# A change to a kernel

A Trainium2 kernel in raw Bass. Each change is traced through the code before it is run; then its result is given, and at the end why.

## The inputs

From the reference program:

~~~python
D_MODEL = 2048
BATCH = 1
SEQ = 256
DEPTH = 1
CHUNK = 64
HEAD_DIM = 64
A_Q_HEADS = D_MODEL // 2 // HEAD_DIM
A_KV_HEADS = A_Q_HEADS // 8
A_GROUP = A_Q_HEADS // A_KV_HEADS
A_WINDOW = 128
A_WINDOW_CHUNKS = A_WINDOW // CHUNK
B_HEADS = D_MODEL // 2 // HEAD_DIM
B_LEFT_CHUNKS = 8
B_REL_CLIP = 256
T5_BUCKETS = 32
T5_MAX_DIST = 128
D_FF = -(-8 * D_MODEL // (3 * 256)) * 256
A_QW = A_Q_HEADS * HEAD_DIM
A_KVW = A_KV_HEADS * HEAD_DIM
B_W = B_HEADS * HEAD_DIM
IN_COLS = A_QW + 2 * A_KVW + 3 * B_W + 2 * D_MODEL
EPS = 1e-6
NEG = -1e30
kernel_name = 'hybrid_swa_sink_chunk_relbias_block'
_drawn_inputs = setup_inputs
def setup_inputs(seed: int = 0) -> dict:
    key = jax.random.key(seed)
    ks = jax.random.split(key, 17)
    def nrm(k, shape, scale):
        return jax.random.normal(k, shape, jnp.float32) * scale
    return {
        'x': nrm(ks[0], (BATCH, SEQ, D_MODEL), 1.0),
        'norm_mix_g': 1.0 + nrm(ks[1], (DEPTH, D_MODEL), 0.02),
        'w_in': nrm(ks[2], (DEPTH, D_MODEL, IN_COLS), D_MODEL ** -0.5),
        'q_norm_a': 1.0 + nrm(ks[3], (DEPTH, HEAD_DIM), 0.02),
        'k_norm_a': 1.0 + nrm(ks[4], (DEPTH, HEAD_DIM), 0.02),
        'sink_a': nrm(ks[5], (DEPTH, A_Q_HEADS), 1.0),
        't5_bias': nrm(ks[6], (T5_BUCKETS, A_Q_HEADS), 0.3),
        'q_norm_b': 1.0 + nrm(ks[7], (DEPTH, HEAD_DIM), 0.02),
        'k_norm_b': 1.0 + nrm(ks[8], (DEPTH, HEAD_DIM), 0.02),
        'rel_bias_b': nrm(ks[9], (DEPTH, B_HEADS, 2 * B_REL_CLIP + 1), 0.3),
        'w_branch_a': nrm(ks[10], (DEPTH, A_QW, D_MODEL), A_QW ** -0.5),
        'w_branch_b': nrm(ks[11], (DEPTH, B_W, D_MODEL), B_W ** -0.5),
        'w_out': nrm(ks[12], (DEPTH, D_MODEL, D_MODEL), D_MODEL ** -0.5),
        'norm_ffn_g': 1.0 + nrm(ks[13], (DEPTH, D_MODEL), 0.02),
        'w_ffn_gate': nrm(ks[14], (DEPTH, D_MODEL, D_FF), D_MODEL ** -0.5),
        'w_ffn_up': nrm(ks[15], (DEPTH, D_MODEL, D_FF), D_MODEL ** -0.5),
        'w_ffn_down': nrm(ks[16], (DEPTH, D_FF, D_MODEL), D_FF ** -0.5),
    }
def setup_inputs(seed=0):
    import zlib
    import numpy as np
    out = dict(_drawn_inputs(seed))
    spreads = {}
    factors = {'norm_mix_g': 8.0,
     'q_norm_a': 8.0,
     'k_norm_a': 8.0,
     'sink_a': 8.0,
     'q_norm_b': 8.0,
     'k_norm_b': 8.0,
     'norm_ffn_g': 3.788}
    for name, (base, spread) in spreads.items():
        noise = np.random.default_rng([zlib.crc32(name.encode()), seed]).standard_normal(out[name].shape)
        drawn = base * np.exp(spread * noise) if base else spread * noise
        out[name] = __import__('jax').numpy.asarray(drawn.astype(out[name].dtype))
    for name, factor in factors.items():
        out[name] = (out[name] * factor).astype(out[name].dtype)
    return out
~~~

## The kernel

This version passes the check below. Parts that the changes do not touch are left out, as marked.

~~~python
from contextlib import ExitStack
import numpy as np
import concourse.bass as bass
from concourse import mybir
F32 = mybir.dt.float32
F32R = mybir.dt.float32r
ACT = mybir.ActivationFunctionType
ALU = mybir.AluOpType
AX = mybir.AxisListType
P = 128
COLS = 512
GROUP = COLS // P
HD = 64
PIECE_KT = 2
CHUNK_KT = 4
RAW_SLOTS = 4
SPLIT_SLOTS = 4
BIAS_SLOTS = 4
FF_BLOCKS = 4
DMA_RING = 2048
UNIT_KT = 4
UNIT = UNIT_KT * COLS
HI_SLOTS = 4
LO_SLOTS = 3
QUAD_SLOTS = 6
Q_STEPS = 48
B_STEPS = 24
B_QUADS = 5
EPS = 1e-6
NEG = -1e30
# ... lines 31 to 37 stand in the diff
    def __init__(self, kind, n, weight, row0, col0, cols, kts, lhs, kt0, pair):
        self.kind = kind
        self.n = n
        self.first = n == 0
        self.weight, self.row0, self.col0, self.cols = weight, row0, col0, cols
        self.kts, self.pieces = kts, kts // PIECE_KT
        self.lhs, self.kt0 = lhs, kt0
        self.pair = pair
        self.piece0 = 0
        self.chunk0 = 0
        self.set = None
        self.slot = 0
        self.done = 0
        self.prev = self.before = None
def plan(d, qa, kva, qb):
    kt = d // P
    kb = qa // P
    jobs = []
    turn = [0]
    def job(kind, n, weight, row0, col0, cols, kts, lhs, kt0, pair=None):
        if pair is None:
            pair = turn[0]
            turn[0] ^= 1
        jobs.append(Job(kind, n, weight, row0, col0, cols, kts, lhs, kt0, pair))
        return jobs[-1]
    b0 = qa + 2 * kva
    ga0 = b0 + 3 * qb
    job("qk", 0, "w_in", 0, 0, COLS, kt, "x", 0)
    job("kv", 0, "w_in", 0, qa, 2 * kva, kt, "x", 0)
    front = len(jobs)
    for n in range(2, d // COLS):
        job("ga", n, "w_in", 0, ga0 + n * COLS, COLS, kt, "x", 0, 0)
    for n in range(2):
        job("gb", n, "w_in", 0, ga0 + d + n * COLS, COLS, kt, "x", 0, 0)
    after = len(jobs)
# ... lines 73 to 95 left out
        j.before = last_of.get(j.pair)
# ... lines 97 to 258 left out
        if loads[i].name == "N3" and loads[i + 1].name == "22":
            loads[i], loads[i + 1] = loads[i + 1], loads[i]
    def last_use(load):
        p = load.panel
        return {"11": lambda: p.unit["M4"].index - 0.5, "12": lambda: p.unit["M7"].index,
                "22": lambda: p.index("M3", "M7"), "21": lambda: p.unit["M4"].index}.get(
                    load.name, lambda: p.unit[load.name].index)()
    for load in loads:
        slot = min(range(slots), key=lambda i: first_free[i] if held[i] is None else last_use(held[i]))
        load.slot = slot
        if held[slot] is not None:
            load.freed = ("sum", held[slot].panel) if held[slot].name == "11" else ("lo", last_use(held[slot]))
        held[slot] = load
        count[slot] += 1
        load.panel.slot[load.name] = slot
        load.panel.landed[load.name] = 16 * count[slot]
    freed = [("sum", load.panel) if load.name == "11" else ("lo", last_use(load)) for load in held]
    return loads, freed
def bucket_runs(buckets=32, max_dist=128):
    rel = np.arange(REL) - ORIGIN
    nb = buckets // 2
    exact = nb // 2
    n = np.abs(rel)
    large = exact + (np.log(np.maximum(n, 1) / exact) / np.log(max_dist / exact) * (nb - exact)).astype(np.int32)
    bucket = ((rel > 0) * nb + np.where(n < exact, n, np.minimum(large, nb - 1))).tolist()
    rising = [ORIGIN + 1, exact - 1, nb + 1, exact - 1]
    runs, i = [], 0
    while i < REL:
        if i == rising[0]:
            runs.append(tuple(rising))
            i += rising[1]
            continue
        count = next((c for c in range(1, REL - i) if bucket[i + c] != bucket[i]), REL - i)
        runs.append((i, count, bucket[i], 1))
# ... lines 293 to 299 stand in the diff
    NB = D // COLS
    QA, QB = w_branch_a.shape[1], w_branch_b.shape[1]
    KVA = (w_in.shape[2] - QA - 3 * QB - 2 * D) // 2
    HA = QA // HD
    KVH = KVA // HD
    PAIRS = QA // P
    NATT = 2 * PAIRS
    NH = COLS // HD
    NG = 2 * KT + 4
    HP = P // 2
    assert T == 2 and KVA == P and QA == QB and t5_heads.shape[0] == HA and S == 4 * HD
    jobs, after_branch = plan(D, QA, KVA, QB)
    PIECES = jobs[-1].piece0 + jobs[-1].pieces
    Q0 = jobs[2].piece0 - Q_STEPS
    HALVES = ((("qk", 1), ("qk", 2)), (("qk", 3), ("qk", 4)), (("qk", 5), ("v", 1)),
              (("ga", 0), ("ga", 1)))
    first_v, heads = plan_heads(KT, HALVES, Q0)
    q_units = [u for panel in heads for u in panel.order]
    q_loads, q_freed = plan_loads(q_units, [2 * RAW_SLOTS + 2 * slot + 2 for slot in range(RAW_SLOTS)] + [0, 1])
    last_q_slots = dict(zip(q_units[-10:], ((2, 2), (1, 0), (0, 1), (2, 2), (1, 0), (0, 1), (2, 2), (1, 0), (0, 1), (2, 2))))
    q_hi_free, q_lo_free = plan_splits(q_units, 0, Q0, 0, q_units[-8:], None, last_q_slots)
    B0 = after_branch.piece0 - B_STEPS
    gates, branches = plan_branch(KT, QA // P, B0, len(heads))
    b_units = [u for panel in branches for u in panel.order]
    b_loads, b_freed = plan_loads(b_units, [B0 - 2 * RAW_SLOTS + 2 * slot + 2 for slot in range(RAW_SLOTS)] + [B0 + 1])
    last_slots = dict(zip(b_units[-4:], ((3, 1), (2, 0), (0, 2), (3, 0))))
    b_hi_free, b_lo_free = plan_splits(b_units, B0, B0, B0 + 4, (), B0 + 4, last_slots)
    third_out, outs = plan_out(KT, len(heads) + len(branches), PIECES)
    last_out, panels = plan_panels(KT, w_ffn_gate.shape[2] // COLS, NB, PIECES + len(outs.order), outs.n + 1)
    units = outs.order + [u for panel in panels for u in panel.order]
    loads, _ = plan_loads(units, [PIECES - 2 * RAW_SLOTS + 2 * slot + 2 for slot in range(RAW_SLOTS)] + [0, 1])
    H_SETS = 1 + max(j.set for j in jobs if j.set is not None)
    SETS = H_SETS + NB
    last_bb = jobs[-1]
    plan_splits(units, PIECES, PIECES, None, own={outs.order[0]: (HI_SLOTS, LO_SLOTS), outs.order[1]: (HI_SLOTS + 1, LO_SLOTS + 1)},
                spare=after_branch.piece0)
    assert PIECES % SPLIT_SLOTS == 0 and jobs[2].piece0 % SPLIT_SLOTS == 0 and B0 % SPLIT_SLOTS == 0
    weights = {"w_in": w_in, "w_branch_a": w_branch_a, "w_branch_b": w_branch_b, "w_out": w_out,
               "w_ffn_gate": w_ffn_gate, "w_ffn_up": w_ffn_up, "w_ffn_down": w_ffn_down}
    ATT_PIECE0 = next(j.piece0 for j in jobs if j.kind == "ga")
    with ExitStack() as ctx:
        top = [nc.sbuf_base + (-nc.sbuf_base) % 64]
        def take(nbytes):
            offset = top[0]
            top[0] += nbytes + (-nbytes) % 32
            return offset
        def at(name, shape, dt, offset):
            return nc.alloc_sbuf_tensor_at(name, shape, dt, offset=offset)
        def sb(name, shape, dt=F32):
            return at(name, shape, dt, take(int(np.prod(shape[1:])) * 4))
        def sem(name):
            return ctx.enter_context(nc.semaphore(name))
        o_raw = take(RAW_SLOTS * CHUNK_KT * COLS * 4)
        raw = at("raw", [P, RAW_SLOTS, CHUNK_KT * COLS], F32, o_raw)
        o_oT_hi = take(KT * S * 4)
        oT_hi = at("oT_hi", [P, KT, S], F32R, o_oT_hi)
        o_w_hi = take(SPLIT_SLOTS * PIECE_KT * COLS * 4)
        w_hi = at("w_hi", [P, SPLIT_SLOTS, PIECE_KT * COLS], F32R, o_w_hi)
        o_oT_lo = take(KT * S * 4)
        oT_lo = at("oT_lo", [P, KT, S], F32R, o_oT_lo)
        o_w_lo = take(SPLIT_SLOTS * PIECE_KT * COLS * 4)
        w_lo = at("w_lo", [P, SPLIT_SLOTS, PIECE_KT * COLS], F32R, o_w_lo)
        quad = [at(f"quad{i}", [P, UNIT], F32, o_raw + i * UNIT * 4) for i in range(QUAD_SLOTS - 1)]
        quad.append(at(f"quad{QUAD_SLOTS - 1}", [P, UNIT], F32, o_oT_lo))
        u_hi = [at(f"u_hi{i}", [P, UNIT], F32R, o_w_hi + (i - 1) * UNIT * 4) for i in range(HI_SLOTS - 1)]
        u_lo = [at(f"u_lo{i}", [P, UNIT], F32R, o_w_lo + (i - 1) * UNIT * 4) for i in range(LO_SLOTS)]
        assert o_raw + (QUAD_SLOTS - 1) * UNIT * 4 <= o_w_hi - UNIT * 4 and o_oT_lo + UNIT * 4 <= o_w_lo - UNIT * 4
        o_xT_hi = take(KT * S * 4)
        o_xT_lo = take(KT * S * 4)
        xT_hi = at("xT_hi", [P, KT, S], F32R, o_xT_hi)
        xT_lo = at("xT_lo", [P, KT, S], F32R, o_xT_lo)
# ... lines 371 to 386 stand in the diff
        os_lo = at("os_lo", [P, 4, COLS], F32R, o_att + 4 * COLS * 4)
        o_sums = at("o_sums", [P, 4, COLS], F32, o_att + 4 * COLS * 4)
        o_blocks = at("o_blocks", [P, 4, COLS], F32, o_att)
        b_quad = quad[0:RAW_SLOTS] + [at(f"quad_b{RAW_SLOTS}", [P, UNIT], F32, o_att + 2 * UNIT * 4)]
        u_lo_b = at("u_lo_b", [P, UNIT], F32R, o_att + 3 * UNIT * 4)
        o_v = take(T * (QB + KVA) * 4)
        v_b = at("v_b", [P, T, QB], F32, o_v)
        v_a = at("v_a", [P, T, KVA], F32, o_v + T * QB * 4)
        t5_sb = at("t5_sb", [HA, t5_heads.shape[1]], F32, o_v)
        table_sb = at("table_sb", [HA, REL], F32, o_v + t5_heads.shape[1] * 4)
        o_bias = take(BIAS_SLOTS * 2 * 2 * P * 4)
        bias = at("bias", [P, BIAS_SLOTS, 2, 2 * P], F32, o_bias)
        bias_hi = at("bias_hi", [P, UNIT], F32R, o_bias)
        still = at("still", [P, P], F32, o_bias)
        u_hi_b = at("u_hi_b", [P, UNIT], F32R, o_v + UNIT * 4)
        h = at("h", [P, T, D], F32, o_v)
        fs_hi = at("fs_hi", [P, 4, COLS], F32R, o_v)
        fs_lo = at("fs_lo", [P, 4, COLS], F32R, o_v + 4 * COLS * 4)
        fs = at("fs", [P, 4, COLS], F32, o_v + 4 * COLS * 4)
        o_gate = take(T * D * 4)
        gate_a = [at(f"gate_a{n}", [P, T, COLS], F32, o_gate + place * T * COLS * 4) for n, place in enumerate((1, 0, 2, 3))]
        ms_lo = at("ms_lo", [P, 4, COLS], F32R, o_gate)
        ms = at("ms", [P, 4, COLS], F32, o_gate)
        xs_hi = at("xs_hi", [P, 4, COLS], F32R, o_gate)
        xs_lo = at("xs_lo", [P, 4, COLS], F32R, o_gate + 4 * COLS * 4)
        xs = at("xs", [P, 4, COLS], F32, o_gate + 4 * COLS * 4)
        part = at("part", [P, T, 2 * COLS], F32, o_gate)
        o_stage = take(4 * 2 * 3 * P * 4)
        prob = at("prob", [P, 2, 2, 3 * P], F32, o_stage)
        probT = at("probT", [P, 2, 2, 3 * P], F32, o_stage + 2 * 2 * 3 * P * 4)
        side_a = at("side_a", [P, T, COLS], F32, o_stage)
        side_b = at("side_b", [P, T, COLS], F32, o_stage + T * COLS * 4)
        staged = at("staged", [P, T, COLS], F32, o_stage + 2 * T * COLS * 4)
        evac = at("evac", [P, T, COLS], F32, o_stage)
        u_hi_stage = at("u_hi_stage", [P, UNIT], F32R, o_stage)
        b_m5 = at("b_m5", [P, GROUP, P], F32, o_stage + UNIT * 4)[:]
        u_hi.append(at(f"u_hi{HI_SLOTS - 1}", [P, UNIT], F32R, o_stage + T * COLS * 4))
        o_ms_hi = take(4 * COLS * 4)
        ms_hi = at("ms_hi", [P, 4, COLS], F32R, o_ms_hi)
# ... lines 426 to 434 stand in the diff
        x_rs = sb("x_rs", [P, T])
        h_ss = sb("h_ss", [P, T, NB])
        h_sum = sb("h_sum", [P, T])
        h_ms = sb("h_ms", [P, T])
        h_warm = sb("h_warm", [P, NB])
        h_rs = sb("h_rs", [P, T])
        q_ss = sb("q_ss", [P, T * NH])
        q_ms = sb("q_ms", [P, T * NH])
        q_rs = sb("q_rs", [P, T * NH])
        top_logit = sb("top_logit", [P, 2, 4])
        minus_top = sb("minus_top", [P, 2, 4])
        row_sum = sb("row_sum", [P, 2, 4])
        sink_gap = sb("sink_gap", [P, 2, 4])
        sink_exp = sb("sink_exp", [P, 2, 4])
        denom = sb("denom", [P, 2, 4])
        inv = sb("inv", [P, 2, 4])
        assert top[0] <= nc.sbuf_usable_end
        table = nc.dram_tensor("bias_table_a", [HA, REL], F32, kind="Internal").ap()
        bank = [ctx.enter_context(nc.psum_tensor(f"bank{i}", [P, COLS], F32)) for i in range(8)]
        S_BANK, T_BANK = 4, 6
        first_x_landed = sem("first_x_landed")
        half_w_landed = [sem(f"half_w_landed{i}") for i in range(FINE_PIECES)]
        half_hi_ready = sem("half_hi_ready")
        half_x_hi_ready = sem("half_x_hi_ready")
        half_xT_ready = sem("half_xT_ready")
        first_landed = [sem(f"first_landed{i}") for i in range(KT // PIECE_KT)]
        landed = [sem(f"landed{i}") for i in range(RAW_SLOTS)]
        early_hi_ready = sem("early_hi_ready")
        early_lo_ready = sem("early_lo_ready")
        hi_ready = sem("hi_ready")
        lo_ready = sem("lo_ready")
# ... lines 466 to 472 stand in the diff
        h_landed = sem("h_landed")
        ident_ready = sem("ident_ready")
        masks_ready = sem("masks_ready")
        gq_ready = sem("gq_ready")
        table_made = sem("table_made")
        still_ready = sem("still_ready")
        pool_step = sem("pool_step")
        dve_step = sem("dve_step")
        x_ss_ready = sem("x_ss_ready")
        x_rs_ready = sem("x_rs_ready")
        h_ss_ready = sem("h_ss_ready")
        h_sum_ready = sem("h_sum_ready")
        h_rs_ready = sem("h_rs_ready")
        x_hi_ready = sem("x_hi_ready")
        scaled_ready = sem("scaled_ready")
        scaled_hi = sem("scaled_hi")
        xT_ready = sem("xT_ready")
        heads_ready = sem("heads_ready")
        q_ss_ready = sem("q_ss_ready")
        q_rs_ready = sem("q_rs_ready")
        heads_normed = sem("heads_normed")
        turned = sem("turned")
        qk_ready = sem("qk_ready")
        v_ready = sem("v_ready")
        scores_ready = sem("scores_ready")
        scores_read = sem("scores_read")
        top_ready = sem("top_ready")
        exp_ready = sem("exp_ready")
        prob_ready = sem("prob_ready")
        prob_turned = sem("prob_turned")
        probT_ready0 = sem("probT_ready0")
        probT_ready1 = sem("probT_ready1")
        o_summed = sem("o_summed")
        o_hi = sem("o_hi")
# ... lines 507 to 619 left out
        def e_bank(panel):
            return bank[3 if panel.kind == "ba" else 3 + 2 * (bank_turn(panel) % 2)]
        x_view = x[0].rearrange("(t p) d -> p t d", p=P)
        block = ctx.enter_context(nc.Block())
        @block.sync
        def _(sp):
            out_view = out[0].rearrange("(t p) d -> p t d", p=P)
            def quad_freed(freed):
                if freed[0] == "sum":
                    sp.wait_ge(sum_ready, sums(freed[1], "Z"))
                else:
                    sp.wait_ge(lo_ready, freed[1] + 1)
            def load_chunk(j, q):
                c = j.chunk0 + q
                slot = c % RAW_SLOTS
                if c < 2 * RAW_SLOTS:
                    sp.wait_ge(lo_ready, 2 * (c - RAW_SLOTS) + 2)
                elif c < 3 * RAW_SLOTS:
                    quad_freed(q_freed[slot])
                elif c < after_branch.chunk0:
                    sp.wait_ge(lo_ready, Q_STEPS + 2 * (c - RAW_SLOTS) + 2)
                elif c < after_branch.chunk0 + RAW_SLOTS:
                    quad_freed(b_freed[slot])
                else:
                    sp.wait_ge(lo_ready, Q_STEPS + B_STEPS + 2 * (c - RAW_SLOTS) + 2)
                w = weights[j.weight]
                rows = slice(j.row0 + q * CHUNK_KT * P, j.row0 + (q + 1) * CHUNK_KT * P)
                src = w[0, rows, bass.ds(j.col0, j.cols)].rearrange("(k p) n -> p k n", p=P)
                dst = raw[:, slot, 0:CHUNK_KT * j.cols].rearrange("p (k n) -> p k n", n=j.cols)
                sp.dma_start(dst, src).then_inc(landed[slot], 16)
            def load_first(j, k):
                width = PIECE_KT * P
                cs = slice(k * width, (k + 1) * width)
                kts = slice(k * PIECE_KT, (k + 1) * PIECE_KT)
# ... lines 654 to 660 stand in the diff
                if k < FINE_PIECES:
                    if k:
                        sp.dma_start(dst[:, 0], src[:, 0]).then_inc(half_w_landed[k], 16)
                    sp.dma_start(dst[:, 1], src[:, 1]).then_inc(first_landed[k], 16)
                else:
                    sp.dma_start(dst, src).then_inc(first_landed[k], 16)
            def load_bias(i):
                b, n = i % 2, i // 2
                slot = i % BIAS_SLOTS
                if i >= BIAS_SLOTS:
                    sp.wait_ge(scores_read, i - BIAS_SLOTS + 1)
                if b:
                    src, pitch, origin = rel_bias_b, rel_bias_b.shape[2], (rel_bias_b.shape[2] - 1) // 2 - ORIGIN
                    parts = ((0, 0, 4 * HD), (HP, 0, 3 * HD))
                else:
                    src, pitch, origin = table, REL, 0
                    parts = ((0, 2 * HD, 2 * HD), (HP, HD, 2 * HD))
                for p0, key0, keys in parts:
                    rows = bass.AP(src.tensor, src.offset + 2 * n * pitch + origin + p0 + key0,
                                   [[1, HP], [pitch, 2], [1, keys]])
                    sp.dma_start(bias[p0:p0 + HP, slot, :, key0:key0 + keys], rows).then_inc(bias_landed[slot], 16)
            def load_quad(load):
                panel, name, slot, freed = load.panel, load.name, load.slot, load.freed
                if freed is None and panel.stage is q_stage:
                    if slot < RAW_SLOTS:
                        sp.wait_ge(lo_ready, 2 * RAW_SLOTS + 2 * slot + 2)
                elif freed is None and panel.stage is b_stage:
                    if slot < RAW_SLOTS:
                        sp.wait_ge(lo_ready, B0 - 2 * RAW_SLOTS + 2 * slot + 2)
                    else:
                        sp.wait_ge(piece_used, B0)
                elif freed is None:
                    if slot < RAW_SLOTS:
                        sp.wait_ge(lo_ready, PIECES - 2 * RAW_SLOTS + 2 * slot + 2)
                    else:
                        sp.wait_ge(piece_used, after_branch.piece0)
# ... lines 697 to 704 left out
                elif panel.kind == "gb":
                    w, row0, col0 = w_in, load.kt0 * P, QA + 2 * KVA + 3 * QB + D + panel.col * COLS
# ... lines 707 to 718 left out
                sp.dma_start(panel.stage.quad[slot][:].rearrange("p (k n) -> p k n", n=COLS), src).then_inc(panel.stage.landed[slot], 16)
# ... lines 720 to 725 left out
            def do_job(j):
# ... lines 727 to 738 left out
                for q in range(j.pieces // 2):
# ... lines 740 to 744 left out
                    if j is jobs[1] and q == 1:
                        for t in range(T):
                            sp.dma_start(x_rows[:, t, :], x_view[:, t, :]).then_inc(rows_landed, 16)
                    i = att_step(j, 2 * q, 4)
                    if i >= 0 and i // 2 < NATT:
                        if i == 0:
                            sp.wait_ge(table_stored, 16)
                            sp.wait_ge(masks_ready, 1)
                        load_bias(i // 2)
            run(sp, do_job)
            for c, load in enumerate(loads):
                if c > 1:
                    load_quad(load)
                if c == H_AFTER:
                    sp.wait_ge(merged, NB)
                    sp.dma_start(h[:], x_view).then_inc(h_landed, 16)
# ... lines 761 to 763 left out
            sp.wait_ge(piece_used, last_gu.index("M3", "M7") + 1)
            sp.wait_ge(out_added0, 16 * (last.down - last.col))
            sp.wait_ge(out_added1, 16 * (last.down - last.col))
            sp.dma_start(part[:], out_view[:, :, cs]).then_inc(part_landed, 16)
            sp.wait_ge(tail_ready, 2)
            sp.dma_start(out_view[:, :, cs][:, :, 0:COLS], part[:, :, 0:COLS]).then_inc(out_stored, 16)
            sp.wait_ge(tail_ready, 3)
            sp.dma_start(out_view[:, 0, cs][:, COLS:], part[:, 0, COLS:]).then_inc(out_stored, 16)
            for q in range(2):
                right = slice(COLS + q * COLS // 2, COLS + (q + 1) * COLS // 2)
                sp.wait_ge(tail_ready, 4 + q)
                sp.dma_start(out_view[:, 1, cs][:, right], part[:, 1, right]).then_inc(out_stored, 16)
            sp.wait_ge(out_added0, 16 * last.down)
            sp.wait_ge(out_added1, 16 * last.down)
            sp.wait_ge(out_stored, 64)
        @block.gpsimd
        def _(pool):
# ... lines 781 to 791 left out
            for first, count, bucket, buckets in runs:
                src = t5_sb[:, bucket:bucket + buckets]
                nc.gpsimd.tensor_copy(table_sb[:, first:first + count],
                                      src if buckets == count else src.to_broadcast([HA, count])).then_inc(table_made, 1)
# ... lines 796 to 801 left out
            rsqrt(x_rs[:], x_ms[:], x_ss[:], D, T, x_rs_ready)
# ... lines 803 to 837 left out
            for panel in panels:
                sum_q(panel)
                if panel.i == 0:
                    store_h(NB - 1)
                    pool.wait_ge(h_sum_ready, 1)
                    rsqrt(h_rs[:], h_ms[:], h_sum[:], D, T, h_rs_ready)
# ... lines 844 to 848 left out
        def _(act):
# ... lines 850 to 870 left out
            def fine_piece_hi(j, k):
# ... lines 872 to 874 left out
                act.wait_ge(first_x_landed if k == 0 else x_landed[k], 16)
                A(xT_hi[:, kt, :], x_turned[:, kt, :], ACT.Copy, scale=g_col[:, kt:kt + 1]).then_inc(half_x_hi_ready, 1)
# ... lines 877 to 880 left out
                A(xT_hi[:, kt + 1, :], x_turned[:, kt + 1, :], ACT.Copy, scale=g_col[:, kt + 1:kt + 2]).then_inc(x_hi_ready, 1)
                act.wait_ge(first_landed[k], 16)
                A(dst[:, COLS:], src[:, COLS:], ACT.Copy).then_inc(hi_ready, 1)
            def gained_to_hi(i):
                act.wait_ge(x_landed[i], 16)
                for c in range(2):
                    kt = 2 * i + c
                    ins = A(xT_hi[:, kt, :], x_turned[:, kt, :], ACT.Copy, scale=g_col[:, kt:kt + 1])
# ... lines 889 to 901 left out
            def turned_to_heads(n, kind, col):
# ... lines 903 to 905 left out
                for t in range(T):
                    if kind == "kv":
                        dst, kvs = kT_a[:, :, tokens(t)], KVH
                        scale = g_col[:, 2 * KT + 1:2 * KT + 2]
                    else:
# ... lines 911 to 915 left out
                        else:
                            scale = g_col[:, 2 * KT + 3:2 * KT + 4]
                    A(dst, bank[T_BANK + t][:, 0:kvs * P].rearrange("p (k s) -> p k s", k=kvs), ACT.Copy,
                      scale=scale).then_inc(qk_ready, 1)
            def head_out(n, t, src):
                if n:
                    act.wait_ge(heads_normed, n)
                cols = src.shape[1]
# ... lines 924 to 949 left out
                if a % 4 == 3:
                    if i + 2 == NATT:
                        split_o(i)
                    copy_probT(i + 1)
            def gate_out(j):
                gate, ready = (gate_a, ga_ready) if j.kind == "ga" else (gate_b, gb_ready)
                act.wait_ge(piece_used, j.piece0 + j.pieces)
                out_of_psum(j, lambda t: gate[j.n][:, t, :], slice(0, COLS)).then_inc(ready, 1)
            def follow(j, k, pieces):
                if j.kind in ("ga", "gb") and k == (1 if (j.kind, j.n) == ("ga", 1) else 3):
                    gate_out(j)
                if j.kind == "ba" and k < 2:
                    open_early_gb(k)
                if j.kind == "bb" and k == (5 if pieces > 4 else 3):
                    turned_to_hi(j, mT_hi, j.n)
                if j.kind == "bb" and j.n == 2 and k == 0:
                    act.wait_ge(ms_summed, 1)
                    A(ms_hi[:], ms[:], ACT.Copy).then_inc(ms_hi_ready, 1)
            def exp_scores(i):
                s = i % 2
                act.wait_ge(top_ready, i + 1)
                for e in range(2):
                    for t in range(T):
                        v = scores_of(prob[:, s], e, t)
                        q = 2 * e + t
                        A(v, v, ACT.Exp, bias=minus_top[:, s, q:q + 1],
                          accum_out=row_sum[:, s, q:q + 1]).then_inc(exp_ready, 1)
                A(sink_exp[:, s, :], sink_gap[:, s, :], ACT.Exp).then_inc(exp_ready, 1)
            def copy_probT(i):
                act.wait_ge(prob_turned, i + 1)
                A(probT[:, i % 2, 0, :], bank[T_BANK][:, 0:3 * P], ACT.Copy).then_inc(probT_ready0, 1)
            def split_o(i):
                act.wait_ge(o_summed, i + 1)
                A(oT_hi[:, (i % 2) * PAIRS + i // 2, :], out_bank(i)[:, 0:S], ACT.Copy).then_inc(o_hi, 1)
# ... lines 984 to 994 stand in the diff
                if j is after_branch:
                    do_branch()
                for k in range(j.pieces):
                    if j.prev is None and k < FINE_PIECES:
                        fine_piece_hi(j, k)
                        continue
                    if j.prev is None:
                        gained_to_hi(k)
                    split_hi(j, k)
                    if j.prev is jobs[0] and k in (3, 5):
                        t = (3, 5).index(k)
                        act.wait_ge(rows_landed, 16 * T)
                        A(x_rows[:, t, :], x_rows[:, t, :], ACT.Square,
                          accum_out=x_ss[:, t:t + 1]).then_inc(x_ss_ready, 1)
                    if j in jobs[-3:-1] and k == 3:
                        early_unit_hi(jobs[-3:-1].index(j))
                    a = att_step(j, k, SPLIT_SLOTS)
                    if a % 4 == 3 and 0 <= a < B0 - ATT_PIECE0:
                        attend(a)
                    if j.prev is not None:
                        follow(j.prev, k, j.pieces)
                    if a % 4 == 3 and 0 <= a < B0 - ATT_PIECE0:
                        exp_scores(2 * (a // 4) + 2)
                    if a % 4 != 3 and 0 <= a < B0 - ATT_PIECE0:
                        attend(a)
            def unit_hi(u):
                panel, st, slot = u.panel, u.panel.stage, u.panel.slot[u.raw]
                if u.name in ("M5", "M6", "M4"):
                    act.wait_ge(sum_ready, sums(panel, {"M5": "P", "M6": "R", "M4": "Z"}[u.name]))
                elif u.name == "M7":
                    act.wait_ge(q_summed, 16 * (panel.n + 1))
                else:
                    act.wait_ge(st.landed[slot], panel.landed[u.raw])
                if u.hi_after:
                    act.wait_ge(piece_used, u.hi_after)
                if st is f_stage and u.hi == HI_SLOTS - 1:
                    act.wait_ge(xT_ready, KT // PIECE_KT + NB)
# ... lines 1032 to 1288 left out
        def _(dve):
# ... lines 1290 to 1305 left out
            def fine_piece_lo(k):
                kt = k * PIECE_KT
                dve.wait_ge(half_x_hi_ready, k + 1)
                V.scalar_tensor_tensor(xT_lo[:, kt, :], x_turned[:, kt, :], g_col[:, kt:kt + 1], xT_hi[:, kt, :].bitcast(F32),
                                       ALU.mult, ALU.subtract).then_inc(half_xT_ready, 1)
                dve.wait_ge(x_hi_ready, k + 1)
                V.scalar_tensor_tensor(xT_lo[:, kt + 1, :], x_turned[:, kt + 1, :], g_col[:, kt + 1:kt + 2],
                                       xT_hi[:, kt + 1, :].bitcast(F32), ALU.mult, ALU.subtract).then_inc(xT_ready, 1)
            def gained_to_lo(i):
                dve.wait_ge(x_hi_ready, i + 1)
                for c in range(2):
                    kt = 2 * i + c
                    ins = V.scalar_tensor_tensor(xT_lo[:, kt, :], x_turned[:, kt, :],
                                                 g_col[:, kt:kt + 1], xT_hi[:, kt, :].bitcast(F32),
                                                 ALU.mult, ALU.subtract)
                ins.then_inc(xT_ready, 1)
            def scale_h(n, sets):
                dve.wait_ge(turned, sets)
                if n:
                    dve.wait_ge(xT_ready, KT // PIECE_KT + n)
                g0 = KT + n * GROUP
                for t in range(T):
                    ins = V.tensor_tensor(by_group(staged[:, t, :]), by_group(bank[T_BANK + t][:]),
                                          g_col[:, g0:g0 + GROUP, None].to_broadcast([P, GROUP, P]), ALU.mult)
# ... lines 1330 to 1413 left out
            def softmax_top(i):
# ... lines 1415 to 1421 left out
                for e in range(2):
                    for t in range(T):
                        q = 2 * e + t
                        tile = bias[:, i % BIAS_SLOTS, e, :] if t else bias[:, i % BIAS_SLOTS, e, P:2 * P]
                        start = NEG if b else sink[:, 2 * n + e:2 * n + e + 1]
# ... lines 1427 to 1434 left out
                else:
                    V.tensor_tensor(sink_gap[:, s, :].rearrange("p (e t) -> p e t", t=T),
                                    sink[:, 2 * n:2 * n + 2, None].to_broadcast([P, 2, T]),
# ... lines 1438 to 1443 left out
                in_order(V.reciprocal(inv[:, s, :], denom[:, s, :]))
                for e in range(2):
                    for t in range(T):
                        v = scores_of(prob[:, s], e, t)
                        V.tensor_scalar(v, v, inv[:, s, 2 * e + t:2 * e + t + 1], None, ALU.mult)\
                            .then_inc(prob_ready, 1)
            def copy_probT(i):
                dve.wait_ge(prob_turned, i + 1)
                V.tensor_copy(probT[:, i % 2, 1, :], bank[T_BANK + 1][:, 0:3 * P]).then_inc(probT_ready1, 1)
            def split_o(i):
                dve.wait_ge(o_hi, i + 1)
                at_kt = (i % 2) * PAIRS + i // 2
                V.tensor_tensor(oT_lo[:, at_kt, :], out_bank(i)[:, 0:S], oT_hi[:, at_kt, :].bitcast(F32),
                                ALU.subtract).then_inc(o_ready, 1)
            def attend(a):
                i = 2 * (a // 4)
                if a % 4 == 0:
                    if i < NATT:
                        softmax_top(i)
                        softmax_top(i + 1)
                    else:
                        split_o(i - 1)
                if a % 4 == 1:
                    if i:
                        split_o(i - 2)
                        split_o(i - 1)
                    softmax_scale(i)
                    if i == 0:
                        softmax_scale(1)
                if a % 4 == 2:
                    copy_probT(i)
                    if i:
                        softmax_scale(i + 1)
                if a % 4 == 3:
# ... lines 1478 to 1484 stand in the diff
                if j is after_branch:
                    do_branch()
                for k in range(j.pieces):
                    if j.prev is None and k < FINE_PIECES:
                        fine_piece_lo(k)
                    elif j.prev is None:
                        gained_to_lo(k)
                    split_lo(j, k)
                    if j is jobs[1]:
                        if k == 1:
                            x_block(0, 0, 0)
                        if k == 2:
                            x_block(1, 0, 1)
                        if k == 3:
                            x_block(3, 1, 1)
                        if k == 4:
                            x_block(2, 1, 0)
                            x_form(2)
                        if k == 5:
                            x_form(0)
                        if k == 6:
                            x_form(1)
                        if k == 7:
                            x_form(3)
                    if j.prev is None and k == 6:
                        for b in range(2):
                            V.tensor_scalar(gq[:, b:b + 1], g_col[:, 2 * KT + 2 * b:2 * KT + 2 * b + 1],
                                            float(HD) ** -0.5, None, ALU.mult).then_inc(gq_ready, 1)
                    if j in jobs[-3:-1] and k == 3:
                        early_unit_lo(jobs[-3:-1].index(j))
                    if j.prev is not None:
                        follow(j.prev, k, j.pieces)
                    if j is last_bb and k == 3:
                        sum_p(outs)
# ... lines 1519 to 1563 left out
            def x_block(form, group, t):
                V.tensor_tensor(by_group(blocks[:, form, :]), xT_hi[:, groups(group), tokens(t)].bitcast(F32),
                                xT_lo[:, groups(group), tokens(t)].bitcast(F32), ALU.add).then_inc(dve_step, 1)
                steps[0] += 1
            def x_form(form):
                dve.wait_ge(dve_step, steps[0])
                if form == 2:
                    ins = V.tensor_tensor(xs[:, 2, :], blocks[:, 0, :], blocks[:, 1, :], ALU.subtract)
                if form == 0:
                    ins = V.tensor_tensor(xs[:, 0, :], blocks[:, 1, :], blocks[:, 3, :], ALU.subtract)
                if form == 1:
                    ins = V.scalar_tensor_tensor(xs[:, 1, :], xs[:, 2, :], -1.0, blocks[:, 3, :], ALU.mult, ALU.subtract)
                if form == 3:
                    ins = V.tensor_tensor(xs[:, 3, :], xs[:, 1, :], blocks[:, 2, :], ALU.add)
# ... lines 1578 to 1727 left out
            def hidden_lo(panel):
                top = [bank[T_BANK + t][:] for t in range(T)]
                first = panel.block_slot == 0
                dve.wait_ge(rows_hi, T * NB + hidden_turned(panel) + (1 if first else T))
                if first:
# ... lines 1733 to 1740 left out
                for t in range(1 if first else T):
# ... lines 1742 to 1782 left out
            def first_unit(u):
# ... lines 1784 to 1806 left out
                if u.name == "M2":
                    dve.wait_ge(piece_used, last_out.unit[f"O{KT // UNIT_KT - 1}"].index + 1)
# ... lines 1809 to 1869 left out
        def _(pe):
# ... lines 1871 to 1889 left out
            def scores(i):
                b, n = i % 2, i // 2
                if i == 0:
                    pe.wait_ge(qk_ready, T * (3 * PAIRS // GROUP + 1))
# ... lines 1894 to 1898 left out
                for t in (1, 0):
                    for e in range(2):
                        rows = slice(e * HD, (e + 1) * HD)
                        keys = slice(0, (t + 1) * P)
                        k = qT[rows, 2 * PAIRS + n, keys] if b else kT_a[rows, 2 * n // (HA // KVH), keys]
                        dst = scores_bank(i, e)[:, 0:2 * P] if t else scores_bank(i, e)[:, 2 * P:3 * P]
                        ins = M(dst, qT[rows, b * PAIRS + n, tokens(t)], k, start=True, stop=True)
# ... lines 1906 to 1918 left out
            def values(i):
# ... lines 1920 to 1925 left out
                for e in range(2):
                    rows = slice(e * HD, (e + 1) * HD)
                    v, col = (v_b, (2 * n + e) * HD) if b else (v_a, 2 * n // (HA // KVH) * HD)
# ... lines 1929 to 1934 left out
            def operand_ready(j, kt):
                g = kt // GROUP
                if j.kind == "bb" and j.first and g == 0:
# ... lines 1938 to 1971 left out
            spin(SPINS)
# ... lines 1973 to 2019 left out
            def rows_of(tiles, kt0, t):
                hi, lo = tiles
# ... lines 2022 to 2139 left out
            def left_ready(panel, group):
                if panel.kind == "gu":
                    pe.wait_ge(xT_ready, KT // PIECE_KT + group + 1)
# ... lines 2143 to 2166 left out
            def out_unit(u):
                pe.wait_ge(hi_ready, u.index + 1)
                first = 4 if u.panel is last_out else 2
# ... lines 2170 to 2174 left out
                for t in range(T):
                    ins = product(u, bank[first + t], *rows_of((mT_hi, mT_lo), u.kt0, t), u.kt0 == 0)
# ... lines 2177 to 2265 left out
                    pe.wait_ge(e_seeded, panel.n + 1)
                    if u is panels[-1].order[-1]:
                        half = COLS // 2
                        product(u, bank[T_BANK], *own(panel, u.kt0, 1), True, 0, half).then_inc(e_left_summed, 1)
                        pe.wait_ge(e_left_added, 1)
                        ins = product(u, bottom(panel), *own(panel, u.kt0, 1), False, half, half)
                    else:
                        ins = product(u, bottom(panel), *own(panel, u.kt0, 1), False)
                ins.then_inc(piece_used, 1)
            for u in outs.order:
                (out_unit if u.name[0] == "U" else outs_unit)(u)
                if u.name == "M2":
                    turn_set(last_bb)
                if u.name == "N3":
                    turn_h(0)
                if u.name == "U2":
                    turn_h(1)
            for u in panels[0].order:
                if u.name[0] == "O":
                    out_unit(u)
                else:
                    unit(u)
                if u.name == "M1":
                    turn_h(NB - 2)
                if u.name == "M2":
                    turn_h(NB - 1)
            for panel in panels[1:]:
                for u in panel.order:
                    unit(u)
                    if u.name == "M2" and panel.prev.kind == "gu":
                        turn_hidden(panel.prev)
_INS = ["x", "w_in", "rel_bias_b", "w_branch_a", "w_branch_b", "w_out",
        "w_ffn_gate", "w_ffn_up", "w_ffn_down"]
# ... lines 2299 to 2309 stand in the diff
    import concourse.bacc as bacc
# ... lines 2311 to 2317 stand in the diff
        args.append(nc.dram_tensor(f"in_{name}", a.shape, mybir.dt.from_np(a.dtype), kind="ExternalInput").ap())
    out = nc.dram_tensor("out", inputs["x"].shape, F32, kind="ExternalOutput").ap()
    build(nc, *args, out)
    r = run_bass_kernel_spmd(nc, [arrays], core_ids=[0])
    return r.results[0]["out"]
~~~

## The check

Each version is built for the chip and then run in the instruction-level simulator with its race detector on. The run must end, and the outputs must be finite and agree with the reference within bounds. A version can fail by a data race, a semaphore race, a deadlock, NaN or inf, wrong values, a read of memory that it has not written, or a refusal by the build. The simulator fills memory that was never written with NaN and refuses most reads of bytes that still belong to an earlier tile. The race detector takes semaphore waits and drains, with what follows from them, as order. Queue order serves between TensorE's matmuls and transposes, except in the row-tile case below; on another engine it does not order a compute instruction's write after an earlier compute instruction's read, whatever the distance. It also counts as data races, when nothing orders them, two engines on one PSUM bank and 32-partition quadrant, reads included; two matmuls from different row tiles of one tiling mode into one bank and quadrant; and two Pool instructions in which different Q7 cores both read or both write the same 16 partitions, the cores being counted from each operand's start partition. A wait on an engine's compute instruction covers its earlier compute instructions. Most reads of SBUF or PSUM bytes last written under another tensor's name are refused, padding included.

## Change 1, to the kernel above

~~~diff
--- before.py
+++ after.py
@@ -31,7 +31,7 @@
 REL = 384
 ACT_TAILS = ((28, 29, 30), (31,), (32,))
 DVE_TAILS = ((29, 30), (31,), (32,))
-SPINS = 10
+SPINS = 8
 FINE_PIECES = 3
 ORIGIN = 255
 class Job:
@@ -293,7 +293,7 @@
         i += count
     return runs
 def build(nc, x, w_in, rel_bias_b, w_branch_a, w_branch_b, w_out, w_ffn_gate, w_ffn_up, w_ffn_down,
-          xT, gains, t5_heads, out):
+          xT, head, t5_heads, out):
     _, S, D = x.shape
     T = S // P
     KT = D // P
@@ -371,16 +371,23 @@
         x21 = at("x21", [P, KT, S], F32, o_xT_hi)[:, 0:GROUP, P:2 * P]
         m5 = at("m5", [P, KT, S], F32, o_xT_hi)[:, 0:GROUP, P:2 * P]
         f21 = at("f21", [P, KT, S], F32, o_xT_lo)[:, 0:GROUP, P:2 * P]
+        ng = NG + HA + -(NG + HA) % 8
+        o_gains = take(ng * 4)
         o_att = take(2 * KT * S * 4)
+        assert o_att == o_gains + ng * 4
+        gains_x = at("gains_x", [P, ng + KT * S], F32, o_gains)
+        g_col = gains_x[:, 0:ng]
+        sink = g_col[:, NG:NG + HA]
         qT = at("qT", [P, 3 * PAIRS, S], F32, o_att)
         kT_a = at("kT_a", [P, KVH, S], F32, o_att + 3 * PAIRS * S * 4)
         mT_hi = at("mT_hi", [P, KT, S], F32R, o_att)
         mT_lo = at("mT_lo", [P, KT, S], F32R, o_att + KT * S * 4)
-        x_rows = at("x_rows", [P, T, D], F32, o_att)
+        x_rows = at("x_rows", [P, T, D], F32, o_att + KT * S * 4)
         fT_hi = at("fT_hi", [P, KT, S], F32R, o_att)
         fT_lo = at("fT_lo", [P, KT, S], F32R, o_att + KT * S * 4)
-        blocks = at("blocks", [P, 4, COLS], F32, o_att + 2 * PAIRS * S * 4)
-        x_turned = at("x_turned", [P, KT, S], F32, o_att + KT * S * 4)
+        blocks = at("blocks", [P, 4, COLS], F32, o_att)
+        x_turned = gains_x[:, ng:].rearrange("p (k s) -> p k s", k=KT)
+        first_x = gains_x[:, 0:ng + S]
         q_m5 = at("q_m5", [P, GROUP, P], F32, o_att + (3 * PAIRS + KVH) * S * 4)[:]
         assert (3 * PAIRS + KVH) * S + GROUP * P <= 2 * KT * S
         os_hi = at("os_hi", [P, 4, COLS], F32R, o_att)
@@ -426,9 +433,7 @@
         gate_b = [at(f"gate_b{n}", [P, T, COLS], F32, (o_ms_hi if n < 2 else o_v) + n % 2 * T * COLS * 4) for n in range(NB)]
         m21 = sb("m21", [P, GROUP, P])
         ident = sb("ident", [P, P])
-        g_col = sb("g_col", [P, NG + HA])
         gq = sb("gq", [P, 2])
-        sink = g_col[:, NG:NG + HA]
         minus_half = sb("minus_half", [P, T * NH])
         x_ss = sb("x_ss", [P, T])
         x_ms = sb("x_ms", [P, T])
@@ -466,7 +471,6 @@
         piece_used = sem("piece_used")
         x_landed = [sem(f"x_landed{i}") for i in range(KT // PIECE_KT)]
         rows_landed = sem("rows_landed")
-        g_landed = sem("g_landed")
         t5_landed = sem("t5_landed")
         table_stored = sem("table_stored")
         bias_landed = [sem(f"bias_landed{i}") for i in range(BIAS_SLOTS)]
@@ -654,7 +658,7 @@
                 src = weights[j.weight][0, cs, bass.ds(j.col0, j.cols)].rearrange("(k p) n -> p k n", p=P)
                 dst = raw[:, k // 2, k % 2 * PIECE_KT * COLS:(k % 2 + 1) * PIECE_KT * COLS].rearrange("p (k n) -> p k n", n=COLS)
                 if k == 0:
-                    sp.dma_start(x_turned[:, 0, :], xT[0][:, 0]).then_inc(first_x_landed, 16)
+                    sp.dma_start(first_x, head).then_inc(first_x_landed, 16)
                     sp.dma_start(x_turned[:, 1, :], xT[0][:, 1]).then_inc(x_landed[0], 16)
                 else:
                     sp.dma_start(x_turned[:, kts, :], xT[k]).then_inc(x_landed[k], 16)
@@ -984,11 +988,9 @@
             last_gate = jobs[jobs.index(after_branch) - 1]
             first = jobs[0]
             act.dma_start(raw[:, 0, 0:COLS], weights[first.weight][0, 0:P, bass.ds(first.col0, COLS)]).then_inc(half_w_landed[0], 16)
-            act.dma_start(g_col[:], gains).then_inc(g_landed, 16)
             act.dma_start(t5_sb[:], t5_heads).then_inc(t5_landed, 16)
             act.wait_ge(ident_ready, 1)
             A(sink_gap[:, 0, :], ident[:, 0:4], ACT.Copy)
-            act.wait_ge(g_landed, 16)
             def do_job(j):
                 if j is jobs[2]:
                     do_heads()
@@ -1478,7 +1480,7 @@
                     if i + 2 == NATT:
                         split_o(i)
                     copy_probT(i + 1)
-            dve.wait_ge(g_landed, 16)
+            dve.wait_ge(first_x_landed, 16)
             def do_job(j):
                 if j is jobs[2]:
                     do_heads()
@@ -2299,11 +2301,13 @@
 def by_k_tile(x):
     s, d = x.shape
     return np.ascontiguousarray(x.T.reshape(d // (PIECE_KT * P), PIECE_KT, P, s).transpose(0, 2, 1, 3))
-def gain_columns(inputs):
+def gains_and_first(inputs, first):
     tiles = [inputs[name][0].reshape(-1, P).T for name in ("norm_mix_g", "norm_ffn_g")]
     pairs = [np.tile(inputs[name][0], 2)[:, None] for name in ("q_norm_a", "k_norm_a", "q_norm_b", "k_norm_b")]
     sink = [np.broadcast_to(inputs["sink_a"][0], (P, inputs["sink_a"].shape[-1]))]
-    return np.ascontiguousarray(np.concatenate(tiles + pairs + sink, axis=1))
+    gains = np.concatenate(tiles + pairs + sink, axis=1)
+    gains = np.pad(gains, ((0, 0), (0, -gains.shape[1] % 8)))
+    return np.ascontiguousarray(np.concatenate([gains, first.reshape(P, -1)], axis=1))
 def t5_by_head(inputs):
     return np.ascontiguousarray(inputs["t5_bias"].T)
 def kernel(**inputs):
@@ -2311,7 +2315,8 @@
     from concourse.bass_utils import run_bass_kernel_spmd
     nc = bacc.Bacc("TRN2", target_bir_lowering=False, num_devices=1, dynamic_dma_scratch_size=DMA_RING)
     arrays, args = {}, []
-    laid_out = {"xT": by_k_tile(inputs["x"][0]), "gains": gain_columns(inputs), "t5_heads": t5_by_head(inputs)}
+    xT = by_k_tile(inputs["x"][0])
+    laid_out = {"xT": xT, "head": gains_and_first(inputs, xT[0][:, 0]), "t5_heads": t5_by_head(inputs)}
     for name in _INS + list(laid_out):
         a = laid_out[name] if name in laid_out else np.ascontiguousarray(inputs[name])
         arrays[f"in_{name}"] = a
~~~

### Trace

1. Hunks in order.
 - `SPINS` goes from 10 to 8 (PE `spin(SPINS)`).
 - The `build` parameter `gains` becomes `head`.
 - At `o_att`: a new `gains_x` starts at `o_gains`, just below `o_att`. `g_col`, `sink`, `x_turned` and `first_x` become views of it. `x_rows` moves to the upper half and `blocks` to the bottom.
 - The separate `g_col` allocation and its `sink` line go.
 - The semaphore `g_landed` goes.
 - The first SP DMA writes `first_x` from `head`, on `first_x_landed`.
 - ACT loses its gains DMA and its `g_landed` wait.
 - DVE waits on `first_x_landed` instead of `g_landed`.
 - On the host, `gain_columns` becomes `gains_and_first`, padded and joined with the first k-tile. `laid_out` carries `head`.

2. Shapes. KT = 16, S = 256, HA = 16, PAIRS = 8, KVH = 2 and NG = 36, so NG + HA = 52. `-(NG + HA) % 8` is (-52) mod 8 = 4, giving ng = 56. The host pad `-gains.shape[1] % 8` is also 4. Host columns are 16 + 16 + 4 + 16 = 52, then 4 zeros, then 256 values of `first`, which makes 312. The destination `gains_x[:, 0:ng + S]` is [128, 312]. `by_k_tile` gives [8, 128, 2, 256], so `xT[0][:, 0]` is [128, 256], in the partition order of the former `xT[0][:, 0]` DMA. Dtypes stay fp32. The argument order `xT`, `head`, `t5_heads`, `out` matches the signature.

3. Views. `x_turned` is `gains_x[:, ng:]` split as (k s), so k-tile 0 is columns 56 to 311, exactly what the head DMA fills. `x_turned[:, 1, :]` is columns 312 to 567, from the next DMA. Pieces 1 to 7 fill the rest. Every column is written under `gains_x` before reading. The gains occupy columns 0 to 51, and no other tensor covers those bytes, so late reads such as `scale_h` and `sink` still find `gains_x` data. The `None` index on a view was already used on `sink`, so `g_col[:, g0:g0 + GROUP, None]` is the same form.

4. Space. `take(ng * 4)` is 224 bytes, a multiple of 32, so `o_att == o_gains + 224` holds. The removed `sb("g_col", ...)` was 208 bytes rounded to 224. The total is unchanged. Addresses remain 4-byte aligned, which is the element rule the Trainium skill gives in "SBUF — State Buffer".

5. Who orders the gains for ACT after its wait goes? In `fine_piece_hi` the first gain-scaled copy is preceded by `act.wait_ge(first_x_landed if k == 0 else x_landed[k], 16)`. At k = 0 that waits for the DMA which now carries the gains too. The Trainium skill, in "DMA: Bandwidth & Descriptors", says a full 16 means all the data landed, and one DMA alone increments this semaphore. Later ACT uses follow that wait in ACT's program. The dummy `A(sink_gap[:, 0, :], ident[:, 0:4], ACT.Copy)` reads no gains.

6. DVE. `dve.wait_ge(first_x_landed, 16)` comes before `do_job`, so `fine_piece_lo`, `gq` and the sink reads are covered. Can it hang? The DMA is SP's first printed one in `load_first` at k = 0 and no DVE signal precedes it. The semaphore is not cleared in printed lines and has one increment, so no ambiguous wait arises.

7. New overlaps, as offsets from `o_att` in bytes. `x_turned`: 0 to 16384. `blocks`: 0 to 8192. `x_rows`: 16384 to 32768. `qT`: 0 to 24576. `kT_a`: 24576 to 26624. `q_m5`: 26624 to 28672. The previous `blocks` offset was 2*8*256*4 = 16384, the start of the previous `x_turned`. So `blocks` covers k-tiles 0 to 7 both before and after, with unchanged instructions between.

8. Is the DVE write of `blocks` ordered after reads of `x_turned`? ACT finishes its job 0 gained copies before the `x_hi_ready` counts that DVE waits on, up to 8. DVE's own reads end with `xT_ready` 8. First `x_block(0, 0, 0)` is in job 1 at k = 1, after `split_lo`. A path back through PE's use of `xT_lo`, `piece_used` and later `hi_ready` would close DVE's own write after read, but the split waits are left out. The byte relation of the pair and its code are both untouched, so this change adds no exposure there.

9. The `x_rows` DMA at job 1, q = 1 now fills 16384 to 32768. Could it destroy pending `x_turned` data? `x_turned` ends at 16384, so no. Nothing printed uses the upper half earlier. ACT waits `rows_landed` at 32 and squares rows at k = 3 and k = 5.

10. Could `qT` overwrite `blocks` too early? `qT[:, 0:4]` is bytes 0 to 4096, forms 0 and 1 of `blocks`. DVE reads `blocks` until `x_form(3)` at job 1, k = 7. ACT's printed `follow` has no branch for "qk" or "kv", and ACT's `do_job` enters `do_heads` only at `jobs[2]`. So head evacuation on ACT begins after its job 1 pieces, and a DVE norm that depends on it belongs in DVE's own `do_heads`, after `x_form(3)`. With `heads_normed` from DVE, then PE's `turned`, then ACT's write, the reads are ordered first. The engine raising `heads_normed` stands in lines left out.

11. `qT[:, 8:16]` lies on x_turned k-tiles 8 to 15, last read in job 0; the same chain orders it. `qT[:, 16:24]`, `kT_a` and `q_m5` lie on `x_rows`, last touched by ACT's Square at job 1, k = 5. ACT then issues `split_hi` for k = 6, whose completion DVE needs for its low split. DVE work in `do_heads` therefore follows the squares, and ACT's head writes follow through `turned`. The writer of `q_m5` is in lines left out; it belongs to the head stage.

12. Later tenants at `o_att` (`mT_hi`, `os_hi`, `o_blocks`, `b_quad`, `fT_hi`) replace `qT`-era data as before; the early tiles are dead by then. Fewer spins shorten PE's warm-up on `still`; no printed semaphore counts them.

13. Weighing: shapes, names, space and the removed semaphore close. The riskiest new access is ACT's `qT[:, 0:4]` write over `blocks`. It is closed by `if j is jobs[2]: do_heads()` with the absence of a "qk" branch in `follow`, apart from the unprinted norm. The forecast is a pass, with a small residue for a data race there.

Verdict before the run: it passes the check (chance of passing: 88 in 100).

### Result

The version passed the check. It also gave the right result on a Trainium2 chip.

## Why change 1 passed

A near version failed with a data race:

~~~text
RaceCondition: Single-core race (core 0)
WRITE(blocks_79) without proper synchronization with prior op WRITE(x_rows_76) that updates rows_landed to 16, but this WRITE only waited on rows_landed >= 0. The prior op is SDMA packets on HWDGE queue of SP (qSPDynamicHW) engines 0,1,2,3,4,5,6,7,8,9,10,11,12,13,14,15 (#21 on engine 0).
Prior Instruction I-175 :  SP DMACopy out=[dt.float32@x_rows_76_set:[[4096, 128], [1, 2048]]] in=[dt.float32@in_x_set:[[2048, 128], [1, 2048]]] queue=qSPDynamicHW mode=Copy oob_is_err=True cce_op=AluOpType.bypass single_packet=False ant_dge_precooked=True  update:S[rows_landed]+=16
[cut]
~~~

From that version to this one:

~~~diff
--- before.py
+++ after.py
@@ -386,5 +386,5 @@
         fT_hi = at("fT_hi", [P, KT, S], F32R, o_att)
         fT_lo = at("fT_lo", [P, KT, S], F32R, o_att + KT * S * 4)
-        blocks = at("blocks", [P, 4, COLS], F32, o_att + 2 * PAIRS * S * 4)
+        blocks = at("blocks", [P, 4, COLS], F32, o_att)
         x_turned = gains_x[:, ng:].rearrange("p (k s) -> p k s", k=KT)
         first_x = gains_x[:, 0:ng + S]
~~~

The weak point is the rearrangement at `o_att`. `x_turned` now begins there, because `gains_x` puts 56 columns (224 bytes) just below it, and `x_rows` moves to `o_att + KT * S * 4`, bytes 16384 to 32768. `blocks` must leave that half. The line that keeps it right is `blocks = at("blocks", [P, 4, COLS], F32, o_att)`, bytes 0 to 8192.

The near version kept `o_att + 2 * PAIRS * S * 4`, which is 16384. Its `blocks` filled 16384 to 24576, the very bytes of `x_rows[:, 0, :]`. SP starts the row DMAs in job 1 at `q == 1`; DVE runs `x_block` from `k == 1` with no wait on `rows_landed` in it. The message names this pair: `WRITE(blocks_79)` against I-175, the `x_rows_76` DMA that raises `rows_landed` to 16, while that `blocks` write "only waited on rows_landed >= 0".

The rule is from the message: an engine's write to bytes that an earlier DMA of SP's queue writes needs an ordering wait. Now no bytes are shared, so none is needed. In the earlier kernel `x_rows` lay at 0 to 16384 and `blocks` at 16384, also disjoint.

`blocks` still covers k-tiles 0 to 7 of `x_turned`, as before. The gains are covered by waits on `first_x_landed` at 16, the full count the Trainium skill requires.

The trace in hindsight. The forecast was right. Step 7 decided it by listing the byte ranges, which show `blocks` (0 to 8192) apart from `x_rows` (16384 to 32768). The trace never posed that pair as a question: step 9 tests the row DMA only against `x_turned`, and step 13 names the `qT` write as riskiest. Steps 8, 10, 11 and the spin remark in step 12 rested partly on left-out lines; the pass settles for the simulator that no race arises from `blocks` over `x_turned`, or from `qT` and `q_m5` over their old tenants. The separate chip run gave the right result.

To carry over. When a change moves one of several tensors that share a region, recompute every tenant's byte range and check each pair alive at the same time, above all a DMA destination against an engine's scratch that never waits on that DMA's semaphore.
